# A change to a kernel

A Trainium2 kernel in raw Bass. Each change is traced through the code before it is run; then its result is given, and at the end why.

## The inputs

From the reference program:

~~~python
D_MODEL = 1024
BATCH = 1
SEQ = 512
DEPTH = 1
HEAD_DIM = 64
NSA_HEADS = 8
NSA_KV_GROUPS = 2
NSA_HPG = NSA_HEADS // NSA_KV_GROUPS
CMP_BLOCK = 32
CMP_STRIDE = 16
CMP_HIDDEN = 256
SEL_BLOCK = 64
SEL_TOPK = 16
NSA_WINDOW = 512
Q_BLOCK = 128
FORCE_SCORE = 1e6
DIL_GROUPS = ((128, 1), (512, 4), (2048, 16))
DIL_HPG = 4
DIL_HEADS = DIL_HPG * len(DIL_GROUPS)
DIL_BLOCK = 128
D_FF = -(-8 * D_MODEL // (3 * 256)) * 256
NSA_Q = NSA_HEADS * HEAD_DIM
NSA_KV = 3 * 2 * NSA_KV_GROUPS * HEAD_DIM
NSA_GATE = NSA_HEADS * 3
DIL_QKV = 3 * DIL_HEADS * HEAD_DIM
MERGE_GATE = 2 * D_MODEL
IN_SPLITS = tuple(int(c) for c in np.cumsum([NSA_Q, NSA_KV, NSA_GATE, DIL_QKV]))
D_IN = NSA_Q + NSA_KV + NSA_GATE + DIL_QKV + MERGE_GATE
NSA_OUT = NSA_HEADS * HEAD_DIM
DIL_OUT = DIL_HPG * HEAD_DIM
N_ALIBI = NSA_HEADS + DIL_HEADS
EPS = 1e-6
NEG_INF = -1e30
TINY = 1e-30
kernel_name = "hybrid_nsa_dilated_alibi_trunk"
_drawn_inputs = setup_inputs
def setup_inputs(seed: int = 0) -> dict:
    key = jax.random.key(seed)
    ks = jax.random.split(key, 16)
    def nrm(k, shape, fan):
        return jax.random.normal(k, shape, jnp.float32) * (fan ** -0.5)
    def gain(k, shape):
        return 1.0 + 0.01 * jax.random.normal(k, shape, jnp.float32)
    return {
        "x": jax.random.normal(ks[0], (BATCH, SEQ, D_MODEL), jnp.float32),
        "norm_mix": gain(ks[1], (DEPTH, D_MODEL)),
        "w_in": nrm(ks[2], (DEPTH, D_MODEL, D_IN), D_MODEL),
        "pe_k": 0.1 * jax.random.normal(ks[3], (DEPTH, CMP_BLOCK, HEAD_DIM), jnp.float32),
        "pe_v": 0.1 * jax.random.normal(ks[4], (DEPTH, CMP_BLOCK, HEAD_DIM), jnp.float32),
        "w_ck1": nrm(ks[5], (DEPTH, CMP_BLOCK * HEAD_DIM, CMP_HIDDEN), CMP_BLOCK * HEAD_DIM),
        "w_ck2": nrm(ks[6], (DEPTH, CMP_HIDDEN, HEAD_DIM), CMP_HIDDEN),
        "w_cv1": nrm(ks[7], (DEPTH, CMP_BLOCK * HEAD_DIM, CMP_HIDDEN), CMP_BLOCK * HEAD_DIM),
        "w_cv2": nrm(ks[8], (DEPTH, CMP_HIDDEN, HEAD_DIM), CMP_HIDDEN),
        "w_up_nsa": nrm(ks[9], (DEPTH, NSA_OUT, D_MODEL), NSA_OUT),
        "w_up_dil": nrm(ks[10], (DEPTH, DIL_OUT, D_MODEL), DIL_OUT),
        "w_out": nrm(ks[11], (DEPTH, D_MODEL, D_MODEL), D_MODEL),
        "norm_ffn": gain(ks[12], (DEPTH, D_MODEL)),
        "w_ffn_in": nrm(ks[13], (DEPTH, D_MODEL, 2 * D_FF), D_MODEL),
        "w_ffn_out": nrm(ks[14], (DEPTH, D_FF, D_MODEL), D_FF),
        "norm_final": gain(ks[15], (D_MODEL,)),
    }
def setup_inputs(seed=0):
    import zlib
    import numpy as np
    out = dict(_drawn_inputs(seed))
    spreads = {}
    factors = {'norm_mix': 8.0, 'pe_k': 8.0, 'pe_v': 10.514, 'norm_ffn': 33.077, 'norm_final': 32.717}
    for name, (base, spread) in spreads.items():
        noise = np.random.default_rng([zlib.crc32(name.encode()), seed]).standard_normal(out[name].shape)
        drawn = base * np.exp(spread * noise) if base else spread * noise
        out[name] = __import__('jax').numpy.asarray(drawn.astype(out[name].dtype))
    for name, factor in factors.items():
        out[name] = (out[name] * factor).astype(out[name].dtype)
    return out
~~~

## The kernel

This version passes the check below. Parts that the changes do not touch are left out, as marked.

~~~python
from contextlib import ExitStack
import concourse.bass as bass
from concourse import mybir
F32 = mybir.dt.float32
F32R = mybir.dt.float32r
I32 = mybir.dt.int32
ALU = mybir.AluOpType
ACT = mybir.ActivationFunctionType
AX = mybir.AxisListType
P = 128
D = 1024
S = 512
KC = D // P
TT = S // P
HD = 64
# ... lines 16 to 18 left out
FF = 2816
FT = FF // P
CMP = 32
PP = 16
# ... lines 23 to 32 left out
VA_N = 280
U_CMP, U_QB, U_KB, U_VB, U_QA, U_KA, U_VA, U_GM, U_UP, U_WO, U_IN, U_OUT = 0, 1, 4, 7, 10, 12, 13, 14, 22, 26, 30, 52
N_UNITS = U_OUT + FT // 2
SLOT = KC * VA_N
# ... lines 37 to 40 left out
S_PLACE = [(1, 384), (2, 0), (1, 0), (0, 0)]
K_OFF = [0, 512, 1024, 896]
K_PLACE = [(3, 0), (4, 0), (5, 0), (4, 384)]
T_CUTS = [(0, 512), (512, 1024), (1024, 1280)]
B_OFF = [0, 128, 384, 640]
B_PLACE = [(1, 256), (0, 0), (0, 256), (1, 0)]
# ... lines 47 to 113 left out
TILE_BANK = {}
# ... lines 115 to 134 left out
def trunk(nc, x, norm_mix, w_in, pe_k, pe_v, w_ck1, w_ck2, w_cv1, w_cv2, w_up_nsa, w_up_dil,
          w_out, norm_ffn, w_ffn_in, w_ffn_out, norm_final, out, scratch):
    with ExitStack() as ctx:
        def sem(name):
            return ctx.enter_context(nc.semaphore(name))
        def at(name, shape, offset, dt=F32):
            return nc.alloc_sbuf_tensor_at(name, [P, *shape], dt, offset=offset)
        A = BASE
        E = A + 32768
        Fo = E + 26624
        B = Fo + 10240
        C = B + 6 * 4 * SLOT
        Dd = C + 16384
        G = Dd + 36864
        H = G + 4 * 4400
        nhi, nlo = (at(f"n_{k}", [KC, S], A + o, F32R) for k, o in (("hi", 0), ("lo", 16384)))
        raw = [at(f"w_raw{i}", [SLOT], B + 4 * SLOT * i) for i in range(2)]
        whi = [at(f"w_hi{i}", [SLOT], B + 4 * SLOT * (2 + i), F32R) for i in range(2)]
        wlo = [at(f"w_lo{i}", [SLOT], B + 4 * SLOT * (4 + i), F32R) for i in range(2)]
# ... lines 154 to 164 left out
        blk = [at(f"blk_{k}", [PP, 2, CMP], E + 4096 * i) for i, k in enumerate("kv")]
# ... lines 166 to 178 left out
        ident = at("ident", [P], G)
# ... lines 180 to 189 left out
        w2k = at("w2k", [2, 2, HD], G + 13056)
        w2v = at("w2v", [2, HD], G + 14080)
        crows = at("crows", [P], G + 14592)
        cvec = at("cvec", [48], G + 15104)
        gate = at("gate", [TT, NH * 3], G + 15296)
        st = at("st", [4, 8], G + 15680)
        ust = at("ust", [2, 4, TT], G + 15808)
        cst = at("cst", [2, 32], G + 15936)
        dm = at("dm", [NG, TT, 4], G + 16192)
        tok = at("tok", [TT, 2, 4], G + 16416)
        dmx = at("dmx", [3, TT, 2], G + 16544)
        de = at("de", [NG, TT, 2], G + 16640)
        dz = at("dz", [NG, TT, 2], G + 16736)
# ... lines 203 to 208 stand in the diff
        yb = at("yb", [2, S], H + 8192)
        sc = at("cmp_p", [TT, NH, CMP], H)
        th = at("tanh_h", [4 * 2 * CMP], H + 4096)
        mhi, mlo = nhi, nlo
        x2 = at("x2", [TT, D], C)
        hhi, hlo = (at(f"h_{k}", [KC, S], Dd + o, F32R) for k, o in (("hi", 0), ("lo", 16384)))
        mt = at("merge_tmp", [2, 3, S], Fo - 2048)
        actt = at("act_t", [FT, S], A)
# ... lines 217 to 219 left out
        gfin = at("gfin", [D], G + 512)
        sq = at("square", [D], H)
        gs = at("gate_scaled", [2, S], H + 4096)
        xg = at("xg", [TT, D], Dd)
        ps = [ctx.enter_context(nc.psum_tensor(f"bank{i}", [P, 512], F32)) for i in range(8)]
        x_in = [sem(f"x_in{i}") for i in range(TT)]
        rows_in, w2_in, gfin_in, x2_in = sem("rows_in"), sem("w2_in"), sem("gfin_in"), sem("x2_in")
        wck_in = [sem("wck_k_in"), sem("wck_v_in")]
        raw_full = [sem("raw_full0"), sem("raw_full1")]
        hi_done, lo_done, w_used = sem("hi_done"), sem("lo_done"), sem("w_used")
        pool_step, consts_ready = sem("pool_step"), sem("consts_ready")
        dve_step = sem("dve_step")
# ... lines 232 to 242 stand in the diff
        ds_ready, ds_max, ds_exp, dstat_out, dstat_in, de_sub, de_exp, dw_ready, dw_out, dw_in = (
            sem(k) for k in ("ds_ready", "ds_max", "ds_exp", "dstat_out", "dstat_in", "de_sub", "de_exp",
                             "dw_ready", "dw_out", "dw_in"))
        dp_ready, dt_ready, dt_evac_act, dt_evac_dve, do_ready, do_evac = (
            sem(k) for k in ("dp_ready", "dt_ready", "dt_evac_act", "dt_evac_dve", "do_ready", "do_evac"))
        cs_ready, cs_added, cs_sub, cs_exp, cp_ready, ct_ready, ct_evac = (
            sem(k) for k in ("cs_ready", "cs_added", "cs_sub", "cs_exp", "cp_ready", "ct_ready", "ct_evac"))
        gate_tanh, gate_ready = sem("gate_tanh"), sem("gate_ready")
        s_ready, s_max, s_exp, p_ready, t_ready, t_hi, t_lo, o_ready, y_half, y_evac = (
            sem(k) for k in ("s_ready", "s_max", "s_exp", "p_ready", "t_ready", "t_hi", "t_lo",
                             "o_ready", "y_half", "y_evac"))
        q_hi, q_lo, k_hi, k_lo, v_hi, v_lo = (sem(k) for k in ("q_hi", "q_lo", "k_hi", "k_lo", "v_hi", "v_lo"))
        y_hi, y_lo = sem("y_hi"), sem("y_lo")
        ab_ready, m_sum, m_hi, m_lo = (sem(k) for k in ("ab_ready", "m_sum", "m_hi", "m_lo"))
        wo_ready, x2_sum, x2_ss, h_turned, h_hi, h_lo = (
            sem(k) for k in ("wo_ready", "x2_sum", "x2_ss", "h_turned", "h_hi", "h_lo"))
        gu_ready, g_scaled, gu_tanh, gt_mul, gu_free = (
            sem(k) for k in ("gu_ready", "g_scaled", "gu_tanh", "gt_mul", "gu_free"))
        a_hi, a_lo, fo_ready, x3_sum, x3_ss, fin_ready, out_done = (
            sem(k) for k in ("a_hi", "a_lo", "fo_ready", "x3_sum", "x3_ss", "fin_ready", "out_done"))
        xg_ready, r3_ready, last_ready = (sem(k) for k in ("xg_ready", "r3_ready", "last_ready"))
        def slot_view(ring, u, k, n):
            return ring[u % 2][:, 0:k * n].rearrange("p (k n) -> p k n", k=k)
        def unit_used(u):
            if u == U_CMP:
                return cmp_tile_ready, 2
# ... lines 269 to 272 left out
            if u < U_IN - 1:
                return w_used, u - U_WO + 1
            return wo_ready, 2 * TT
        def rows_of(g):
            return slice(HD * g, HD * g + HD)
# ... lines 278 to 283 stand in the diff
            w_in_v = w_in[0].rearrange("(k p) n -> p k n", p=P)
            def load(u):
                if u >= 2:
                    sp_.wait_ge(lo_done, u - 1)
                full = raw_full[u % 2]
                if u < U_UP:
                    dst = slot_view(raw, u, KC, VA_N if u == U_VA else 256)
                    if U_QA <= u < U_KA:
                        cuts = [(128 * h + HD * t, 128 * h + HD * t + HD, C_Q + 256 * t + 128 * (u - U_QA) + HD * h)
# ... lines 293 to 297 left out
                    else:
                        c = C_KC if u == U_CMP else C_QB + 256 * (u - U_QB) if u < U_QA else C_GM + 256 * (u - U_GM)
                        for k in (4,) if u == U_CMP else (0, 4):
                            sp_.dma_start(dst[:, k:k + 4, :], w_in_v[:, k:k + 4, c:c + 256]).then_inc(full, 16)
                        return
                    for a, b, c in cuts:
                        sp_.dma_start(dst[:, :, a:b], w_in_v[:, :, c:c + b - a]).then_inc(full, 16)
                elif u < U_WO:
                    cols = slice(256 * (u - U_UP), 256 * (u - U_UP) + 256)
                    dst = slot_view(raw, u, 6, 256)
                    for t in range(2):
                        src = w_up_nsa[0, 256 * t:256 * t + 256, cols].rearrange("(j d) n -> d j n", d=HD)
                        sp_.dma_start(dst[HD * t:HD * t + HD, 0:4, :], src).then_inc(full, 16)
                    src = w_up_dil[0, :, cols].rearrange("(t p) n -> p t n", p=P)
                    sp_.dma_start(dst[:, 4:6, :], src).then_inc(full, 16)
                else:
                    dst = slot_view(raw, u, 2, D)
                    for k in range(2):
                        r = 256 * (u - U_WO) + P * k if u < U_IN else 256 * (u - U_OUT) + P * k
                        w = w_out if u < U_IN else w_ffn_out
                        sp_.dma_start(dst[:, k, :], w[0, r:r + P, :]).then_inc(full, 16)
# ... lines 319 to 324 left out
            def dil_merge(half):
                sp_.wait_ge(ds_exp, 6 * half + 6)
                for g in (1, 2):
                    d = scratch[half][g - 1]
                    sp_.dma_start(d.rearrange("(p r) e -> p r e", r=4), dm[:, g, :, :]).then_inc(dstat_out, 16)
                sp_.wait_ge(dstat_out, 32 * half + 32)
                for g in (1, 2):
                    sp_.dma_start(tok[:, :, g - 1, :],
                                  scratch[half][g - 1].rearrange("(i p) e -> p i e", p=P)).then_inc(dstat_in, 16)
                sp_.wait_ge(dw_ready, half + 1)
                for g in (1, 2):
                    sp_.dma_start(scratch[half][g + 1].rearrange("(i p) e -> p i e", p=P),
                                  dw[:, g, :, :]).then_inc(dw_out, 16)
                sp_.wait_ge(dw_out, 32 * half + 32)
# ... lines 339 to 353 stand in the diff
                sp_.dma_start(w2k[:, :, r, :], w_ck2[0].rearrange("(m p) d -> p m d", p=P)).then_inc(w2_in, 16)
            sp_.dma_start(w2v[:], w_cv2[0].rearrange("(m p) d -> p m d", p=P)).then_inc(w2_in, 16)
            def permute_rows(g):
                sp_.wait_ge(tile_evac_act, evac_count(LAST_TILE[U_VB + g]))
                sp_.dma_start(v_rows[g - 1].rearrange("(i p) n -> p i n", p=P), vnat[g - 1][:]).then_inc(v_rows_out[g - 1], 16)
                sp_.wait_ge(v_rows_out[g - 1], 16)
                sp_.dma_start(vb[:, g, :, :], v_rows[g - 1].rearrange("(t r) n -> t r n", r=4)).then_inc(v_rows_in[g - 1], 16)
            for job, n in SCHEDULE:
                if job == "tile" and n and TILES[n][1] == 0:
                    load(TILES[n][0] + 2)
                    if TILES[n][0] in (U_VB + 2, U_VB + 3):
                        permute_rows(TILES[n][0] - U_VB - 1)
# ... lines 366 to 370 left out
            sp_.dma_start(gfin[:], norm_final.partition_broadcast(P)).then_inc(gfin_in, 16)
            for u in range(U_UP + 2, U_IN):
                load(u)
            gt_v = w_ffn_in[0].rearrange("(k p) n -> p k n", p=P)
            def load_in(s, j, count):
                sp_.wait_ge(lo_done, count)
                dst = slot_view(raw, s, KC, 256)
                for half in range(2):
                    sp_.dma_start(dst[:, :, P * half:P * half + P],
# ... lines 380 to 386 stand in the diff
            with sp_.Fori(0, FT // 4) as i:
                for s in range(2):
                    sp_.wait_ge(lo_done, i * 2 + (U_OUT + s - 1))
                    dst = slot_view(raw, s, 2, D)
                    for k in range(2):
                        sp_.dma_start(dst[:, k, :], w_ffn_out[0, bass.ds((i * 2 + s) * 256 + P * k, P), :]
# ... lines 393 to 402 left out
        def _(pool):
            steps = [0]
            def link(ins):
                steps[0] += 1
                ins.then_inc(pool_step, 1)
                pool.wait_ge(pool_step, steps[0])
            link(pool.memset(ident[:], 0.0))
            pool.affine_select(out=ident[:], in_=ident[:], compare_op=ALU.not_equal, fill=1.0, base=0,
                               pattern=[[-1, P]], channel_multiplier=1).then_inc(consts_ready, 1)
            pool.iota(dist[:], [[-1, S]], base=384, channel_multiplier=1).then_inc(consts_ready, 1)
            link(pool.memset(cmask[:], 0.0))
            link(pool.affine_select(out=cmask[:], in_=cmask[:], compare_op=ALU.is_ge, fill=NEG, base=384,
                                    pattern=[[-1, S]], channel_multiplier=1))
            pool.affine_select(out=mask0[:], in_=cmask[:, 256:512], compare_op=ALU.is_ge, fill=NEG, base=0,
                               pattern=[[1, 256]], channel_multiplier=-1).then_inc(consts_ready, 1)
            pool.iota(distc[:], [[P, TT], [-16, CMP]], base=-31, channel_multiplier=1).then_inc(consts_ready, 1)
# ... lines 419 to 424 stand in the diff
                                   ALU.subtract).then_inc(m_lo, 1)
            pool.wait_ge(gfin_in, 16)
            pool.wait_ge(h_lo, 2 * TT)
            for t in range(3):
                pool.wait_ge(x3_sum, 2 * t + 2)
                pool.tensor_tensor(xg[:, t, :], x2[:, t, :], gfin[:], ALU.mult).then_inc(xg_ready, 1)
        @block.scalar
        def _(act):
            def split_hi(u):
# ... lines 434 to 437 left out
                act.copy(whi[u % 2][:, 0:n], raw[u % 2][:, 0:n]).then_inc(hi_done, 1)
            for row, src in ((0, norm_mix[0]), (8, norm_ffn[0])):
                act.dma_start(crows[row:row + 8, :], src.rearrange("(a b) -> a b", b=P)).then_inc(rows_in, 16)
            for row, src in ((16, pe_k), (32, pe_v)):
                act.dma_start(crows[row:row + PP, :],
                              src[0].rearrange("(a two) d -> a (two d)", two=2)).then_inc(rows_in, 16)
            act.wait_ge(first_raw, 16)
            act.copy(whi[0][:, 0:1024], raw[0][:, 0:1024]).then_inc(first_hi, 1)
            for t in range(TT):
# ... lines 447 to 449 left out
                act.activation(xsq[:, t % 2, :], xs[:, t, :], ACT.Square,
                               accum_out=st[:, 0, t:t + 1]).then_inc(ss_ready, 1)
            act.wait_ge(cvec_ready, 1)
            def turned_hi(k):
                act.wait_ge(n_turned, k + 1)
                act.activation(nhi[:, k, :], ps[k % 4][:], ACT.Copy, scale=cvec[:, k:k + 1]).then_inc(n_hi, 1)
# ... lines 456 to 458 left out
            act.copy(whi[0][:, 1024:2048], raw[0][:, 1024:2048]).then_inc(hi_done, 1)
            for k in range(5, KC):
                turned_hi(k)
            def tile(n):
# ... lines 463 to 466 left out
                    return
                b = ps[TILE_BANK[n]]
                if u >= U_GM:
                    act.wait_ge(tile_evac_dve, evac_count(n))
                    f = 2 * (u - U_GM) + a
# ... lines 472 to 477 stand in the diff
                            act.wait_ge(v_rows_in[1], 16)
                    dst = va[:, a, :] if u == U_VA else vb[:, 0, a, :] if u == U_VB else vnat[u - U_VB - 1][:, a, :]
                    act.activation(dst, b[:, 0:256], ACT.Copy, scale=st[:, 3, a:a + 1]).then_inc(tile_evac_act, 1)
            def cmp_hidden():
                act.wait_ge(h_ready, 1)
                act.activation(th[:], ps[2][:, 0:256], ACT.Tanh, scale=0.5).then_inc(h_tanh, 1)
# ... lines 484 to 503 left out
            for job, n in SCHEDULE:
# ... lines 505 to 529 left out
                elif job == "split_q":
# ... lines 531 to 534 left out
                    rows = rows_of(n // 4)
                    act.copy(qst[n % 2][rows, :], qa[rows, n % 4, :]).then_inc(q_hi, 1)
# ... lines 537 to 544 left out
                elif job == "split_v":
# ... lines 546 to 549 left out
                    act.copy(vst[n % 2][:, :, HD:2 * HD], v_columns(n % 2, n // 2)).then_inc(v_hi, 1)
# ... lines 551 to 564 left out
                elif job == "out" and n % 2:
# ... lines 566 to 568 left out
                    act.copy(ytmp[0:HD, :], ps[6][HD:P, :]).then_inc(y_half, 1)
# ... lines 570 to 578 left out
            for t in range(TT):
# ... lines 580 to 585 left out
                for v in ((), (0,), (), (1, 2, 3))[t]:
# ... lines 587 to 589 left out
                    act.activation(sq[:], x2[:, v, :], ACT.Square, accum_out=st[:, 1, v:v + 1]).then_inc(x2_ss, 1)
            def ffn_in(i, s):
                o = 1 - s
                act.wait_ge(raw_full[o], i * 32 + (raw_count(U_IN + 1 + s)))
                act.wait_ge(gu_ready, i * 2 + (s + 1))
                act.copy(whi[o][:, 0:2048], raw[o][:, 0:2048]).then_inc(hi_done, 1)
# ... lines 596 to 608 left out
            act.wait_ge(gu_free, 24)
            with act.Fori(0, FT // 4) as i:
                for s in range(2):
# ... lines 612 to 615 left out
                    act.copy(whi[o][:, 0:2048], raw[o][:, 0:2048]).then_inc(hi_done, 1)
            def square(t):
# ... lines 618 to 620 left out
                act.activation(sq[:], x2[:, t, :], ACT.Square, accum_out=st[:, 2, t:t + 1]).then_inc(x3_ss, 1)
            def final_scale(t):
                act.wait_ge(xg_ready, t + 1)
                act.wait_ge(r3_ready, t // 2 + 1)
                act.activation(xg[:, t, :], xg[:, t, :], ACT.Copy, scale=st[:, 3, t:t + 1]).then_inc(fin_ready, 1)
# ... lines 626 to 633 left out
        def _(dve):
            steps = [0]
            def link(ins):
                steps[0] += 1
                ins.then_inc(dve_step, 1)
                dve.wait_ge(dve_step, steps[0])
            def split_lo(u):
                dve.wait_ge(hi_done, u + 1)
                n = unit_parts(u)[1]
                dve.tensor_tensor(wlo[u % 2][:, 0:n], raw[u % 2][:, 0:n], whi[u % 2][:, 0:n].bitcast(F32),
                                  ALU.subtract).then_inc(lo_done, 1)
            def rsqrt(ss, v, y, t1, done=None):
                link(dve.tensor_scalar(v, ss, 1.0 / D, EPS, ALU.mult, ALU.add))
                link(dve.tensor_scalar(t1.bitcast(I32), v.bitcast(I32), 1, None, ALU.logical_shift_right))
                link(dve.tensor_scalar(y.bitcast(I32), t1.bitcast(I32), -1.0, float(0x5F3759DF), ALU.mult, ALU.add))
                for step in range(3):
                    link(dve.tensor_tensor(t1, y, y, ALU.mult))
                    link(dve.scalar_tensor_tensor(out=t1, in0=t1, scalar=-0.5, in1=v, op0=ALU.mult, op1=ALU.mult))
                    last = dve.scalar_tensor_tensor(out=y, in0=t1, scalar=1.5, in1=y, op0=ALU.add, op1=ALU.mult)
                    if done and step == 2:
                        last.then_inc(done[0], 1)
# ... lines 655 to 660 stand in the diff
            dve.wait_ge(first_hi, 1)
            dve.tensor_tensor(wlo[0][:, 0:1024], raw[0][:, 0:1024], whi[0][:, 0:1024].bitcast(F32),
                              ALU.subtract).then_inc(first_lo, 1)
            for k in range(KC):
                dve.wait_ge(n_hi, k + 1)
                dve.scalar_tensor_tensor(out=nlo[:, k, :], in0=ps[k % 4][:], scalar=cvec[:, k:k + 1],
                                         in1=nhi[:, k, :].bitcast(F32), op0=ALU.mult, op1=ALU.subtract).then_inc(n_lo, 1)
                if k == 4:
                    dve.wait_ge(hi_done, 1)
                    dve.tensor_tensor(wlo[0][:, 1024:2048], raw[0][:, 1024:2048], whi[0][:, 1024:2048].bitcast(F32),
# ... lines 671 to 677 stand in the diff
                        out=lo[:, k, P * t:P * t + P], in0=bank[:, P * (k % 4):P * (k % 4) + P],
                        scalar=gain[:, k:k + 1], in1=hi[:, k, P * t:P * t + P].bitcast(F32),
                        op0=ALU.mult, op1=ALU.subtract)
                ins.then_inc(done, 1)
            def dil_bias():
                dve.wait_ge(consts_ready, 5)
                m2i = mask2[:].bitcast(I32)
                link(dve.tensor_scalar(m2i, dist[:, 384:512], 3, None, ALU.bitwise_and))
                link(dve.tensor_scalar(mask2[:], m2i, 0.0, NEG, ALU.is_gt, ALU.mult))
                link(dve.tensor_tensor(mask2[:], mask2[:], cmask[:, 384:512], ALU.add))
                for h in range(4):
                    for g, (a, b, mask) in enumerate(((0, 256, mask0[:]), (256, 384, cmask[:, 384:512]), (384, 512, mask2[:]))):
                        ins = dve.scalar_tensor_tensor(
                            out=dbias[:, h, a:b], in0=dist[:, 512 - (b - a):512],
                            scalar=-SLOPE_DIL[g][h] * min(DIL[g], 4), in1=mask, op0=ALU.mult, op1=ALU.add)
                link(ins)
            def cmp_bias():
                for h in range(NH):
                    ins = dve.scalar_tensor_tensor(out=cbias[:, :, h, :], in0=distc[:], scalar=-SLOPE_NSA[h],
                                                   in1=maskc[:], op0=ALU.mult, op1=ALU.add)
                link(ins)
            def nsa_bias(h):
                link(dve.scalar_tensor_tensor(out=nbias[:, h % 2, :], in0=dist[:], scalar=-SLOPE_NSA[h],
                                              in1=cmask[:], op0=ALU.mult, op1=ALU.add))
            def tile(n):
                u, a = TILES[n]
                if a == 0:
# ... lines 705 to 726 stand in the diff
                elif not by_act(n):
                    dve.wait_ge(tile_ready, n - 1)
                    src, row = ps[TILE_BANK[n]][:], rrow[:]
                    if u < U_VB:
                        g = (u - U_QB) % 3
                        dst = (qb if u < U_KB else kb)[:, 2 * g + a, :]
                        if g:
                            dst = dst.rearrange("p (r t) -> p r t", r=4)
                            src, row = (v.rearrange("p (t r) -> p r t", r=4) for v in (src, row))
                    elif u < U_KA:
                        dst = qa[:, 2 * (u - U_QA) + a, :]
                    elif u == U_KA:
                        if a == 0:
                            dve.wait_ge(v_rows_in[0], 16)
                        dst = ka[:, a, :]
                    else:
                        dst = gm[:, 2 * (u - U_GM) + a, :]
# ... lines 744 to 749 stand in the diff
                                         in1=ps[2][:, 0:256], op0=ALU.add, op1=ALU.mult).then_inc(hs_ready, 1)
                dil_bias()
            def cmp_kv():
                link(dve.memset(kc[:], 0.0))
                link(dve.memset(vc[:], 0.0))
                dve.wait_ge(kv_ready, 1)
                for g in range(2):
                    rows, cols = slice(HD * g, HD * g + HD), slice(CMP * g, CMP * g + CMP)
                    ins = dve.tensor_scalar(kc[rows, cols], ps[3][rows, cols], 0.5, None, ALU.mult)
                ins.then_inc(kv_evac, 1)
                dve.wait_ge(kv_ready, 2)
                dve.tensor_scalar(vc[:, :, 0:HD], ps[2][:, 128:256].rearrange("p (g d) -> p g d", g=2), 0.5, None, ALU.mult).then_inc(kv_evac, 1)
# ... lines 762 to 764 left out
            def dil_scores(n):
# ... lines 766 to 771 left out
                for i in range(TT):
                    a, b = dil_cuts(g)[i]
                    bank, c = B_PLACE[i] if g == 0 else (0, P * i)
# ... lines 775 to 821 left out
            def dil_out(n):
# ... lines 823 to 825 left out
                rows = slice(HD * hh, HD * hh + HD)
# ... lines 827 to 830 left out
                else:
                    dve.wait_ge(do_evac, n - 1)
                    yv = y.rearrange("p (t r) -> p r t", r=4)
                    dve.tensor_tensor(yv, o.rearrange("p (r t) -> p r t", r=4), yv, ALU.add).then_inc(do_evac, 1)
            def cmp_scores():
                dve.wait_ge(cs_ready, 1)
                for i in range(TT):
                    dst, bias = (v[:, i].rearrange("p (g j) n -> p j g n", g=2) for v in (sc, cbias))
                    src = ps[i // 2][:, 256 * (i % 2):256 * (i % 2) + 256].rearrange("p (j g n) -> p j g n", j=4, g=2)
# ... lines 840 to 847 left out
            def cmp_scale():
# ... lines 849 to 857 left out
                dve.tensor_tensor(s3, s3, cst[:, 1].unsqueeze(2).to_broadcast([P, 32, CMP]),
                                  ALU.mult).then_inc(cp_ready, 1)
            def split_q(h):
                rows, others = rows_of(h // 4), rows_of(1 - h // 4)
# ... lines 862 to 864 left out
            def split_k(m):
                rows = rows_of(m // 2)
# ... lines 867 to 879 left out
            def scores(n):
# ... lines 881 to 885 left out
                for i in range(TT):
                    bank, c = S_PLACE[i]
# ... lines 888 to 906 left out
            def head_out(h):
                dve.wait_ge(y_half, h + 1)
                dve.tensor_tensor(ya[rows_of(h // 4), h % 4, :], ps[6][0:HD, :], ytmp[0:HD, :], ALU.add).then_inc(y_evac, 1)
            def y_split_lo(part):
                for k in ((0, 1), (2,))[part]:
                    a, b, src = ((4, 6, yb[:]), (0, 3, ya[:, 0:3, :]), (3, 4, ya[:, 3:4, :]))[k]
                    dve.wait_ge(y_hi, k + 1)
                    dve.tensor_tensor(ylo[:, a:b, :], src, yhi[:, a:b, :].bitcast(F32), ALU.subtract).then_inc(y_lo, 1)
# ... lines 915 to 955 left out
            for f in range(KC):
# ... lines 957 to 959 left out
                if f == 0:
                    dve.wait_ge(gm_tanh, 2 * KC)
# ... lines 962 to 968 left out
                dve.tensor_tensor(mt[:, f % 2, 2, :], mt[:, f % 2, 0, :], mt[:, f % 2, 1, :], ALU.add).then_inc(m_sum, 1)
# ... lines 970 to 972 left out
            dve.sem_inc(gu_free, 2)
            dve.sem_inc(gu_tanh, 2)
            dve.wait_ge(x2_in, 16 * TT)
            def residual(t, factor, ready, done):
                for half in range(2):
                    dve.wait_ge(ready, 2 * t + half + 1)
                    q = x2[:, t, 512 * half:512 * half + 512]
                    dve.scalar_tensor_tensor(out=q, in0=ps[2 * t + half][:], scalar=factor, in1=q,
                                             op0=ALU.mult, op1=ALU.add).then_inc(done, 1)
            def h_low(t):
                for half in range(2):
                    dve.wait_ge(h_hi, 2 * t + half + 1)
                    turned_lo(hlo, hhi, ps[2 * t + half], cvec[:, 8:16], t, half, h_lo)
            for t in range(TT):
                residual(t, 0.5, wo_ready, x2_sum)
                if t:
                    h_low(t - 1)
# ... lines 990 to 995 stand in the diff
                dve.wait_ge(hi_done, i * 2 + (U_IN + 2 + s))
                dve.tensor_tensor(wlo[o][:, 0:2048], raw[o][:, 0:2048], whi[o][:, 0:2048].bitcast(F32),
# ... lines 998 to 1004 stand in the diff
                dve.wait_ge(gu_free, i * 2 + (s + 1))
                dve.scalar_tensor_tensor(out=tm[:, s, :], in0=tg[:, s, :], scalar=1.0, in1=gs[:, s, :],
                                         op0=ALU.add, op1=ALU.mult).then_inc(gt_mul, 1)
# ... lines 1008 to 1014 stand in the diff
            for s in range(2):
                ffn_in_lo(FT // 2 - 1, s)
                if s:
                    dve.wait_ge(a_hi, 1)
                    dve.tensor_tensor(alo[:, 0, :, :], actt[:, 0:2, :], ahi[:, 0, :, :].bitcast(F32),
                                      ALU.subtract).then_inc(a_lo, 1)
                ffn_in_act(FT // 2 - 1, s)
            dve.wait_ge(gu_free, 24)
            with dve.Fori(0, FT // 4) as i:
                for s in range(2):
# ... lines 1025 to 1028 left out
                    dve.wait_ge(hi_done, i * 2 + (U_OUT + 2 + s))
                    dve.tensor_tensor(wlo[o][:, 0:2048], raw[o][:, 0:2048], whi[o][:, 0:2048].bitcast(F32),
                                      ALU.subtract).then_inc(lo_done, 1)
            dve.wait_ge(gfin_in, 16)
            dve.wait_ge(h_lo, 2 * TT)
# ... lines 1034 to 1043 left out
            dve.tensor_scalar(xg[:, 3, :], xg[:, 3, :], st[:, 3, 3:4], None, ALU.mult).then_inc(last_ready, 1)
        @block.tensor
        def _(pe):
            def split_product(dst, w, x_, start, stop):
                pe.matmul(dst, w[0], x_[0], start=start, stop=False)
                pe.matmul(dst, w[0], x_[1], start=False, stop=False)
                return pe.matmul(dst, w[1], x_[0], start=False, stop=stop)
# ... lines 1051 to 1055 left out
            pe.wait_ge(consts_ready, 1)
            pe.transpose(ps[4][:, 0:48], crows[0:48, :], ident[0:48, 0:48]).then_inc(rows_turned, 1)
            def turn_x(k):
# ... lines 1059 to 1064 left out
                ins.then_inc(n_turned, 1)
# ... lines 1066 to 1070 left out
            def tile(n):
                u, a = TILES[n]
                if a == 0 and n:
                    pe.wait_ge(hi_done, u + 1)
                    pe.wait_ge(lo_done, u + 1)
                bank = TILE_BANK[n]
# ... lines 1077 to 1081 left out
                for k in range(KC):
                    if n == 0:
                        if k % 4 == 0:
                            pe.wait_ge(lo_done if k else first_lo, 1)
# ... lines 1086 to 1088 left out
                    if natural:
                        cols = VA_N if u == U_VA else 256
                        ins = split_product(ps[bank][:, 0:cols], [v[:, k, P * a:P * a + P] for v in (nhi, nlo)],
                                            [v[:, k, :] for v in w], k == 0, k == KC - 1)
                    else:
                        wk = [v[:, k, P * a:P * a + P] for v in w]
                        ins = split_product(ps[bank][:], wk, (nhi[:, k, :], nlo[:, k, :]), k == 0, k == KC - 1)
                ins.then_inc(cmp_tile_ready if u == U_CMP else tile_ready, 1)
# ... lines 1097 to 1103 stand in the diff
                            ins = pe.matmul(o, wck[kv][:, q, P * m:P * m + P], blk[kv][:, q].rearrange("p g c -> p (g c)"),
                                            start=(q == 0), stop=(q == PP - 1))
                ins.then_inc(h_ready, 1)
            def cmp_kv():
                pe.wait_ge(w2_in, 48)
                pe.wait_ge(hs_ready, 1)
# ... lines 1110 to 1120 left out
            def dil_scores(n):
# ... lines 1122 to 1126 left out
                rows = slice(HD * hh, HD * hh + HD)
                q, k = qb[rows, 2 * g + t, :], kb[rows, 2 * g + t, :]
                for i in range(TT):
                    lo = P * (i - 1) if g == 0 and i else P * i
                    bank, c = B_PLACE[i] if g == 0 else (0, P * i)
# ... lines 1132 to 1137 left out
            def dil_turn(n):
# ... lines 1139 to 1146 left out
                if g == 0:
                    for j in range(TT):
                        bank, c = ps[2 + j // 2], 256 * (j % 2)
# ... lines 1150 to 1160 left out
            def dil_out(n):
# ... lines 1162 to 1168 left out
                rows = slice(HD * hh, HD * hh + HD)
# ... lines 1170 to 1193 left out
            def scores(n):
# ... lines 1195 to 1201 left out
                for i in range(TT):
                    bank, c = S_PLACE[i]
# ... lines 1204 to 1208 left out
            def turn(n):
# ... lines 1210 to 1214 left out
                for js in ((0,), (1, 3), (2,)):
                    for j in js:
                        bank, c = K_PLACE[j]
# ... lines 1218 to 1222 left out
            def out_(n):
# ... lines 1224 to 1231 left out
                    pe.matmul(o[:], vc[CMP * j:CMP * j + CMP, g, :], pc_t[CMP * j:CMP * j + CMP, g, :],
                              start=True, stop=False)
                pe.wait_ge(t_lo, 3 * n + 3)
                pe.wait_ge(v_lo, 2 * g + b + 1)
                for k in range(TT):
                    for c, p_ in ((0, pthi), (HD, ptlo)):
# ... lines 1238 to 1246 stand in the diff
                    cmp_kv()
                elif job == "dil_scores":
                    dil_scores(n)
                elif job == "dil_turn":
                    dil_turn(n)
# ... lines 1252 to 1263 left out
            for f in range(KC):
# ... lines 1265 to 1267 left out
                if f % 2 == 0:
                    pe.wait_ge(hi_done, u + 1)
                    pe.wait_ge(lo_done, u + 1)
# ... lines 1271 to 1303 left out
            for c in range(4):
                pe.wait_ge(m_hi, 2 * c + 2)
                pe.wait_ge(m_lo, 2 * c + 2)
                pe.wait_ge(hi_done, U_WO + c + 1)
                pe.wait_ge(lo_done, U_WO + c + 1)
                if c == 0:
                    w_out_unit(c, (2, 3))
                    pe.wait_ge(m_sum, KC)
                ins = w_out_unit(c, range(2 if c == 0 else TT), turn_x2 if c == 3 else None)
                if c < 3:
                    ins.then_inc(w_used, 1)
# ... lines 1315 to 1332 stand in the diff
            pe.wait_ge(hi_done, U_OUT + 1)
            pe.wait_ge(lo_done, U_OUT + 1)
            pe.wait_ge(a_lo, 1)
            ffn_out(0, (2, 3), True, False)
            pe.wait_ge(gu_free, 24)
            ffn_out(0, (0, 1), True, False).then_inc(w_used, 1)
            pe.wait_ge(hi_done, U_OUT + 2)
            pe.wait_ge(lo_done, U_OUT + 2)
            pe.wait_ge(a_lo, 2)
            ffn_out(1, range(TT), False, False).then_inc(w_used, 1)
            with pe.Fori(1, FT // 4) as i:
                for s in range(2):
                    pe.wait_ge(hi_done, i * 2 + (U_OUT + s + 1))
                    pe.wait_ge(lo_done, i * 2 + (U_OUT + s + 1))
                    pe.wait_ge(a_lo, i * 2 + (s + 1))
                    ffn_out(s, range(TT), False, False).then_inc(w_used, 1)
            pe.wait_ge(hi_done, N_UNITS)
            pe.wait_ge(lo_done, N_UNITS)
            pe.wait_ge(a_lo, FT // 2)
# ... lines 1352 to 1378 left out
~~~

## The check

Each version is built for the chip and then run in the instruction-level simulator with its race detector on. The run must end, and the outputs must be finite and agree with the reference within bounds. A version can fail by a data race, a semaphore race, a deadlock, NaN or inf, wrong values, a read of memory that it has not written, or a refusal by the build. The simulator fills memory that was never written with NaN and refuses most reads of bytes that still belong to an earlier tile.

## Change 1, to the kernel above

~~~diff
--- before.py
+++ after.py
@@ -203,6 +203,8 @@
         dw = at("dw", [NG, TT, 2], G + 16832)
         dwl = at("dwl", [2, TT, 2], G + 16928)
         rrow = at("rrow", [S], H + 12288)
+        rdiag = at("r_diag", [TT, P], H + 8192)
+        ones = at("ones", [P], H + 10240)
         rhalf = at("rhalf", [2, TT], H + 14368)
         ctmp = at("cmp_tmp", [2, S], Fo)
         ya = at("ya", [4, S], H)
@@ -232,11 +234,14 @@
         rows_turned, cvec_ready = sem("rows_turned"), sem("cvec_ready")
         ss_ready, n_turned, n_hi, n_lo = (sem(k) for k in ("ss_ready", "n_turned", "n_hi", "n_lo"))
         first_raw, first_hi, first_lo = (sem(k) for k in ("first_raw", "first_hi", "first_lo"))
-        r_ready, r_out, r_in = (sem(k) for k in ("r_ready", "r_out", "r_in"))
+        r_ready, rdiag_ready, r_spread, rrow_ready, ones_ready = (
+            sem(k) for k in ("r_ready", "rdiag_ready", "r_spread", "rrow_ready", "ones_ready"))
+        cmp_tile_evac, rhalf_ready = sem("cmp_tile_evac"), sem("rhalf_ready")
         tile_ready, tile_evac_act, tile_evac_dve = (sem(k) for k in ("tile_ready", "tile_evac_act", "tile_evac_dve"))
         gm_tanh = sem("gm_tanh")
-        cmp_tile_ready, blk_ready, h_ready, h_tanh, hs_ready = (
-            sem(k) for k in ("cmp_tile_ready", "blk_ready", "h_ready", "h_tanh", "hs_ready"))
+        cmp_tile_ready, blk_zeroed, blk_same, blk_cross, h_ready, h_tanh, hs_ready = (
+            sem(k) for k in ("cmp_tile_ready", "blk_zeroed", "blk_same", "blk_cross", "h_ready",
+                              "h_tanh", "hs_ready"))
         kv_ready, kv_evac = sem("kv_ready"), sem("kv_evac")
         v_rows_out = [sem("v_rows1_out"), sem("v_rows2_out")]
         v_rows_in = [sem("v_rows1_in"), sem("v_rows2_in")]
@@ -278,6 +283,15 @@
         def v_columns(b, g):
             return va[:, :, 128 * b + HD * g:128 * b + HD * g + HD]
         v_rows = [nc.dram_tensor(f"v_rows{g}", (S, 256), F32, kind="Internal").ap() for g in (1, 2)]
+        def blk_part(eng, a, g, s):
+            rows = slice(HD * s, HD * s + HD)
+            src = ctmp[HD * g:HD * g + HD, a, :].rearrange("p (s q c) -> p s q c", s=2, q=8)[:, s]
+            code = cvec[rows, 16 + PP * a:32 + PP * a].rearrange("p (b q) -> p b q", q=8)
+            for b in range(2):
+                ins = eng.tensor_tensor(
+                    blk[a][rows, 8 * b:8 * b + 8, g, 0:31], src[:, :, b:b + 31],
+                    code[:, b, :].unsqueeze(2).to_broadcast([HD, 8, 31]), ALU.add)
+            return ins
         block = ctx.enter_context(nc.Block())
         @block.sync
         def _(sp_):
@@ -339,15 +353,7 @@
                 for g in (1, 2):
                     sp_.dma_start(dwl[:, g - 1, :, :],
                                   scratch[half][g + 1].rearrange("(p r) e -> p r e", r=4)).then_inc(dw_in, 16)
-            def spread_r(norm):
-                sp_.wait_ge(r_ready, norm + 1)
-                flat = scratch[2][norm]
-                sp_.dma_start(flat.rearrange("(t p) -> p t", p=P), st[:, 3, 0:4],
-                              allow_slow_non_contiguous=True).then_inc(r_out, 16)
-                sp_.wait_ge(r_out, 16 * norm + 16)
-                sp_.dma_start(rrow[:], flat.partition_broadcast(P)).then_inc(r_in, 16)
             load(2)
-            spread_r(0)
             for kv, w in enumerate((w_ck1, w_cv1)):
                 sp_.dma_start(wck[kv][:], w[0].rearrange("(a p) n -> p a n", p=P)).then_inc(wck_in[kv], 16)
             for r in range(2):
@@ -380,7 +386,6 @@
                                   gt_v[:, :, bass.ds(j * P + FF * half, P)]).then_inc(raw_full[s], 16)
             for s in range(2):
                 load_in(s, s, U_IN + s - 1)
-            spread_r(1)
             with sp_.Fori(1, FT // 2) as i:
                 for s in range(2):
                     load_in(s, i * 2 + s, i * 2 + (U_IN + s - 1))
@@ -419,6 +424,16 @@
             link(pool.memset(maskc[:], 0.0))
             pool.affine_select(out=maskc[:], in_=maskc[:], compare_op=ALU.is_ge, fill=NEG, base=-31,
                                pattern=[[P, TT], [-16, CMP]], channel_multiplier=1).then_inc(consts_ready, 1)
+            pool.memset(ones[:], 1.0).then_inc(ones_ready, 1)
+            pool.wait_ge(n_turned, KC)
+            pool.memset(blk[0][:], 0.0).then_inc(blk_zeroed, 1)
+            pool.memset(blk[1][:], 0.0).then_inc(blk_zeroed, 1)
+            pool.wait_ge(blk_zeroed, 2)
+            for a in range(2):
+                pool.wait_ge(cmp_tile_evac, a + 1)
+                for g in range(2):
+                    ins = blk_part(pool, a, g, g)
+                ins.then_inc(blk_same, 1)
             for f in range(KC):
                 pool.wait_ge(m_hi, f + 1)
                 pool.tensor_tensor(mlo[:, f, :], mt[:, f % 2, 2, :], mhi[:, f, :].bitcast(F32),
@@ -472,6 +487,8 @@
                     act.activation(gm[:, f, :], gm[:, f, :], ACT.Tanh, scale=0.5).then_inc(gm_tanh, 1)
                 elif by_act(n):
                     act.wait_ge(tile_ready, n - 1)
+                    if u == U_VB and a == 0:
+                        act.wait_ge(rhalf_ready, 1)
                     if u == U_VA:
                         act.activation(gate[:, a, :], b[:, 256:VA_N], ACT.Tanh, scale=rhalf[:, 0, a:a + 1]).then_inc(gate_tanh, 1)
                         if a == 0:
@@ -655,6 +672,14 @@
                         dve.wait_ge(*done)
                     else:
                         link(last)
+            def r_diagonal(norm):
+                ins = dve.tensor_tensor(rdiag[:], ident[:].unsqueeze(1).to_broadcast([P, TT, P]),
+                                        st[:, 3, 0:4].unsqueeze(2).to_broadcast([P, TT, P]), ALU.mult)
+                ins.then_inc(rdiag_ready, 1)
+            def spread_r(norm, bank):
+                dve.wait_ge(r_spread, norm + 1)
+                dve.tensor_copy(rrow[:], ps[bank][:]).then_inc(rrow_ready, 1)
+                dve.wait_ge(rrow_ready, norm + 1)
             dve.wait_ge(rows_turned, 1)
             dve.tensor_copy(cvec[:], ps[4][:, 0:48]).then_inc(cvec_ready, 1)
             dve.wait_ge(cvec_ready, 1)
@@ -671,7 +696,9 @@
                                       ALU.subtract).then_inc(lo_done, 1)
             dve.wait_ge(ss_ready, TT)
             rsqrt(st[:, 0, 0:4], st[:, 0, 4:8], st[:, 3, 0:4], st[:, 3, 4:8], (r_ready, 1))
-            dve.tensor_scalar(rhalf[:, 0, :], st[:, 3, 0:4], 0.5, None, ALU.mult)
+            dve.wait_ge(consts_ready, 1)
+            r_diagonal(0)
+            dve.tensor_scalar(rhalf[:, 0, :], st[:, 3, 0:4], 0.5, None, ALU.mult).then_inc(rhalf_ready, 1)
             def turned_lo(lo, hi, bank, gain, t, half, done):
                 for k in range(4 * half, 4 * half + 4):
                     ins = dve.scalar_tensor_tensor(
@@ -705,22 +732,11 @@
                     split_lo(u + 1)
                 if u == U_CMP:
                     if a == 0:
-                        link(dve.memset(blk[0][:], 0.0))
-                        link(dve.memset(blk[1][:], 0.0))
+                        spread_r(0, 0)
                     dve.wait_ge(cmp_tile_ready, a + 1)
-                    if a == 0:
-                        dve.wait_ge(r_in, 16)
-                    link(dve.tensor_tensor(ctmp[:, a, :], ps[4 + a][:], rrow[:], ALU.mult))
-                    for g in range(2):
-                        for s in range(2):
-                            rows = slice(HD * s, HD * s + HD)
-                            src = ctmp[HD * g:HD * g + HD, a, :].rearrange("p (c q s) -> p s q c", q=8, s=2)[:, s]
-                            code = cvec[rows, 16 + PP * a:32 + PP * a].rearrange("p (b q) -> p b q", q=8)
-                            for b in range(2):
-                                ins = dve.tensor_tensor(
-                                    blk[a][rows, 8 * b:8 * b + 8, g, 0:31], src[:, :, b:b + 31],
-                                    code[:, b, :].unsqueeze(2).to_broadcast([HD, 8, 31]), ALU.add)
-                    ins.then_inc(blk_ready, 1)
+                    dst = ctmp[:, a, :].rearrange("p (s q c) -> p c q s", s=2, q=8)
+                    src, row = (v.rearrange("p (c q s) -> p c q s", q=8, s=2) for v in (ps[4 + a][:], rrow[:]))
+                    dve.tensor_tensor(dst, src, row, ALU.mult).then_inc(cmp_tile_evac, 1)
                 elif u == U_VA:
                     dve.wait_ge(gate_tanh, a + 1)
                     dve.tensor_scalar(gate[:, a, :], gate[:, a, :], 0.5, 0.5, ALU.mult, ALU.add).then_inc(gate_ready, 1)
@@ -744,6 +760,13 @@
                     scale = QSCALE if u < U_KB or U_QA <= u < U_KA else 1.0
                     dve.scalar_tensor_tensor(out=dst, in0=src, scalar=scale, in1=row,
                                              op0=ALU.mult, op1=ALU.mult).then_inc(tile_evac_dve, 1)
+                    if u == U_QB:
+                        if a == 0:
+                            dve.wait_ge(blk_zeroed, 2)
+                            dve.wait_ge(cmp_tile_evac, 2)
+                        for g in range(2):
+                            ins = blk_part(dve, a, g, 1 - g)
+                        ins.then_inc(blk_cross, 1)
             def cmp_hidden():
                 dve.wait_ge(h_tanh, 1)
                 dve.scalar_tensor_tensor(out=hs[:].rearrange("p a b -> p (a b)"), in0=th[:], scalar=1.0,
@@ -990,6 +1013,7 @@
             h_low(TT - 1)
             dve.wait_ge(x2_ss, TT)
             rsqrt(st[:, 1, 0:4], st[:, 1, 4:8], st[:, 3, 0:4], st[:, 3, 4:8], (r_ready, 2))
+            r_diagonal(1)
             link(dve.tensor_scalar(rhalf[:, 1, :], st[:, 3, 0:4], 0.5, None, ALU.mult))
             def ffn_in_lo(i, s):
                 o = 1 - s
@@ -998,7 +1022,6 @@
                                   ALU.subtract).then_inc(lo_done, 1)
             def ffn_in_act(i, s):
                 dve.wait_ge(gu_ready, i * 2 + (s + 2))
-                dve.wait_ge(r_in, 32)
                 dve.wait_ge(gu_tanh, i * 2 + (s + 1))
                 dve.tensor_tensor(gs[:, s, :], ps[2 * s][:], rrow[:], ALU.mult).then_inc(g_scaled, 1)
                 dve.wait_ge(gu_tanh, i * 2 + (s + 3))
@@ -1008,7 +1031,12 @@
                 dve.wait_ge(gt_mul, i * 2 + (s + 3))
                 dve.tensor_tensor(actt[:, i * 2 + s, :], ps[2 * s + 1][:], tm[:, s, :],
                                   ALU.mult).then_inc(gu_free, 1)
-            with dve.Fori(0, FT // 2 - 1) as i:
+            ffn_in_lo(0, 0)
+            spread_r(1, 4)
+            ffn_in_act(0, 0)
+            ffn_in_lo(0, 1)
+            ffn_in_act(0, 1)
+            with dve.Fori(1, FT // 2 - 1) as i:
                 for s in range(2):
                     ffn_in_lo(i, s)
                     ffn_in_act(i, s)
@@ -1097,7 +1125,8 @@
             def cmp_hidden():
                 for kv in range(2):
                     pe.wait_ge(wck_in[kv], 16)
-                    pe.wait_ge(blk_ready, kv + 1)
+                    pe.wait_ge(blk_same, kv + 1)
+                    pe.wait_ge(blk_cross, kv + 1)
                     for m in range(2):
                         o = ps[2][:, 64 * (2 * kv + m):64 * (2 * kv + m) + 64]
                         for q in range(PP):
@@ -1238,9 +1267,16 @@
                         ins = pe.matmul(o[:, P * k:], vst[b][:, k, c:c + P], p_[:, K_OFF[k]:K_OFF[k] + P * (TT - k)],
                                         start=False, stop=(b == 1 and k == TT - 1 and c == HD))
                 ins.then_inc(o_ready, 1)
+            def spread_r(norm, bank):
+                pe.wait_ge(rdiag_ready, norm + 1)
+                pe.matmul(ps[bank][:], ones[:], rdiag[:].rearrange("p t q -> p (t q)"),
+                          start=True, stop=True).then_inc(r_spread, 1)
+            pe.wait_ge(ones_ready, 1)
             for job, n in SCHEDULE:
                 if job == "tile":
                     tile(n)
+                    if n == 1:
+                        spread_r(0, 0)
                 elif job == "cmp_hidden":
                     cmp_hidden()
                 elif job == "cmp_kv":
@@ -1315,18 +1351,23 @@
             turn_x2(TT - 1)
             pe.wait_ge(h_lo, 2 * TT - 1)
             pe.sem_inc(gu_ready, 1)
-            with pe.Fori(0, FT // 2) as i:
+            def ffn_in(i, s, first=False):
+                pe.wait_ge(hi_done, i * 2 + (U_IN + s + 1))
+                pe.wait_ge(lo_done, i * 2 + (U_IN + s + 1))
+                pe.wait_ge(gu_free, i * 2 + (s + 1))
+                for half in range(2):
+                    for k in range(KC):
+                        if first and half == 0 and k == 4:
+                            pe.wait_ge(h_lo, 2 * TT)
+                        w = [slot_view(r, s, KC, 256)[:, k, P * half:P * half + P] for r in (whi, wlo)]
+                        ins = split_product(ps[2 * s + half][:], w, (hhi[:, k, :], hlo[:, k, :]), k == 0, k == KC - 1)
+                ins.then_inc(gu_ready, 1)
+            ffn_in(0, 0, True)
+            spread_r(1, 4)
+            ffn_in(0, 1)
+            with pe.Fori(1, FT // 2) as i:
                 for s in range(2):
-                    pe.wait_ge(hi_done, i * 2 + (U_IN + s + 1))
-                    pe.wait_ge(lo_done, i * 2 + (U_IN + s + 1))
-                    pe.wait_ge(gu_free, i * 2 + (s + 1))
-                    for half in range(2):
-                        for k in range(KC):
-                            if s == 0 and half == 0 and k == 4:
-                                pe.wait_ge(h_lo, 2 * TT)
-                            w = [slot_view(r, s, KC, 256)[:, k, P * half:P * half + P] for r in (whi, wlo)]
-                            ins = split_product(ps[2 * s + half][:], w, (hhi[:, k, :], hlo[:, k, :]), k == 0, k == KC - 1)
-                    ins.then_inc(gu_ready, 1)
+                    ffn_in(i, s)
             def ffn_out(s, tiles, first, last):
                 return to_tokens((ahi[:, s], alo[:, s]), [slot_view(r, s, 2, D) for r in (whi, wlo)],
                                  tiles, first, last, fo_ready)
~~~

### Trace

1. The diff in order.
- New SBUF: `rdiag` at H+8192, [4,128] fp32, and `ones` at H+10240, [128] fp32.
- Semaphores: `r_out`, `r_in` and `blk_ready` go. `rdiag_ready`, `r_spread`, `rrow_ready`, `ones_ready`, `cmp_tile_evac`, `rhalf_ready`, `blk_zeroed`, `blk_same` and `blk_cross` come.
- `blk_part` is a helper for a quarter of the `blk` fill.
- SP: both `spread_r` calls (DRAM round trip) go.
- Pool: memset of `ones`, memsets of `blk`, and the same-half `blk_part`.
- ACT: a wait on `rhalf_ready` at the first `U_VB` tile.
- DVE: `r_diagonal`, a new `spread_r`, a new `ctmp` layout, cross-half `blk_part` after the `U_QB` tiles, and the first FFN-in trip peeled.
- PE: the `blk_same`/`blk_cross` waits, a ones-matmul into bank 0 after tile 1 and into bank 4 after `ffn_in(0, 0)`, with the loop peeled.

2. Algebra of the spread. `rdiag[p,t,q] = ident[p,q] * st[p,3,t]`. The matmul gives out[m, 128t+q] = sum over p of ones[p,m]·rdiag[p,t,q] = r[q,t], provided every `ones[p,m]` is 1.0. The output is 512 fp32, 2048 bytes, one bank. Both operands are F32 SBUF, K=128 and M=128. This is legal, and `rrow` gets r of token 128t+q on every partition.

3. First spread, ordering.
- DVE: `rsqrt(..., (r_ready, 1))` ends with a wait on `r_ready`, so `st[:,3]` is complete before `r_diagonal(0)` reads it. `ident` is covered by `dve.wait_ge(consts_ready, 1)`: Pool links the memset, and the first increment comes from the `affine_select` on `ident`.
- PE waits `ones_ready` 1, then `rdiag_ready` 1, and writes bank 0.
- DVE waits `r_spread` 1, copies bank 0 to `rrow`, then waits `rrow_ready` 1 before reading `rrow`.
- Bank 0 last held transposes k=0 and 4. The final DVE read of it feeds `nlo[:,4]`, which tile 0 consumes before the spread; the PE waits for that are in left-out lines.
- Who next takes bank 0 depends on `TILE_BANK`, which is left out. No fault shows in the printed lines.

4. Layout of `ctmp`. The old read was "(c q s) -> s q c"; the write now goes through "(s q c) -> c q s", with 2·8·32 = 512 elements. `blk_part` reads "(s q c)"[:, s], giving [q, c] and columns b to b+30, the same values as before. The s/q/c counts agree, so the fill is equivalent.

5. Ownership of `blk`. Pool zeroes both, increments `blk_zeroed` twice and waits for 2, then writes rows of s=g at plane g. DVE waits `blk_zeroed` 2 and `cmp_tile_evac` 2, then writes rows of s=1-g at plane g.
- g=0: Pool partitions 0–63, DVE 64–127. g=1: reversed. The bytes are disjoint.
- PE waits for `blk_same` and `blk_cross` at kv+1. Each is raised by one engine on the last instruction of its pair.
- Could the earlier instruction of a pair be unfinished? The Trainium skill's GPSIMD page warns that consecutive Pool instructions are not a barrier between Q7 cores. Nothing reads across here within Pool, though, and the increment waits for all cores. On Vector the queue is strict FIFO, and the removed code also put its increment on the last of eight instructions. The count closes: 2 and 2.

6. Deadlock question on this part. `blk_zeroed` needs `n_turned` 8, which needs only x, ACT and DVE. `blk_cross` comes after the `U_QB` evacuations; PE's `cmp_hidden` needs it, and its place in `SCHEDULE` is left out. `cmp_tile_evac` needs DVE's `spread_r(0, 0)`, hence PE after tile 1; tile 1 writes bank 5 and needs no evacuation by then as printed. No cycle is visible.

7. `rhalf_ready` reaches 1 after `rhalf[:,0]` is written, so ACT's reads of `st[:,3]` and `rhalf` are ordered behind it. `r_spread` and `rrow_ready` stand in for the dropped `r_in` dependence.

8. Second spread, liveness of `rdiag` and `ones`. `yb` is at H+8192 with [2,512] fp32, 4096 bytes: H+8192 to H+12288. `rdiag` covers H+8192 to H+10240, which is `yb[:,0,:]`. `ones` covers H+10240 to H+10752, which is `yb[:,1,0:128]`. Is `yb` written between the two spreads, and is `ones` written again?
- `y_split_lo` has `(4, 6, yb[:])`, subtracting all of `yb` into `ylo[:, 4:6, :]`. So both planes, all 512 columns and 128 partitions, must hold the dilated result; `dil_out` accumulates into such rows.
- `rdiag` is rewritten by `r_diagonal(1)` after `yb` is dead, so it is sound.
- `ones` has a single writer under that name: `pool.memset(ones[:], 1.0)` in Pool's constant section. Pool's stream is printed to its end and holds no second memset. The name is new, so an unchanged left-out line cannot fill it by name, and the diff has no other write.
- Other printed tenants of H late in the kernel: `sq` (H to H+4096), `gs` (H+4096 to H+8192), `rrow` (from H+12288) and `rhalf` (from H+14368). None restores 1.0. Left-out lines 217–219 may place more there; they would hold data, not ones.

9. Following the effect. `spread_r(1, 4)` on PE waits `rdiag_ready` 2 and multiplies with `ones[p,m] = yb[p,1,m]`, if nothing else overlaid it. Then `rrow[m, 128t+q] = yb[q,1,m]·r[q,t]` instead of r[q,t]. DVE copies bank 4 to `rrow`, and `ffn_in_act` uses it in `gs = ps[2s]·rrow` for all 22 hidden tiles. The gate product is scaled by attention output that differs per partition. The factor is finite, signed and far from 1, so the FFN residual is wrong at every token. `norm_ffn` carries a factor of about 33, so the FFN branch is not small beside the residual.

10. Would a race or memory check speak first? The first `ones` read precedes `r_spread` 1, which DVE waits on long before the dilated heads. The later `yb` writes come before `y_hi`/`y_lo`, the merge, `m_hi` and the h transposes, all before `ffn_in(0, 0)` on PE. Pool's memset is ordered by `ones_ready`. The bytes were written, so they are not NaN. These are fixed-offset allocations that the kernel aliases deliberately, so no tile release is involved.

11. Remaining places.
- Bank 4 at the second spread: DVE's last read there is `h_low(2)`, covered by `h_lo` 8 inside `ffn_in(0, 0, True)`.
- DVE's copy sits after `ffn_in_lo(0, 0)`, so `lo_done` is not held back.
- PE's peel leaves trips 1 to 21. DVE's peel covers trip 0, the loop 1 to 20, and the old tail 21. Counts match.
- `gu_free` starts at 2, so `ffn_in(0, 0)` passes its wait for 1.

12. The early spread, `blk` split and loop peels trace cleanly. The certain fault on every schedule is the second spread multiplying by `yb` data where 1.0 is needed. The forecast is a run that ends with finite outputs outside the bounds. A refusal of the aliased read is the lesser alternative.

Verdict before the run: it gives wrong values (chance of passing: 4 in 100).

### Result

The version read memory that it had not written, or went out of bounds.

~~~text
RuntimeError: Attempt to read data for sbuf tensor ones_117 (id: 74) accessed memory that's potentially conflicting with
  - yb_121 (line 141, 
~~~

## Trying a fix

Steps 8 and 9 found this fault. `ones_117`, the tensor read, is `ones` at H+10240; `yb_121` is `yb`, whose plane 1 overlies it. The cut message's `line 141` belongs to `yb`. This repair restores 1.0 once `yb` is dead and makes the second matmul wait for it.

~~~diff
--- before.py
+++ after.py
@@ -441,4 +441,5 @@
             pool.wait_ge(gfin_in, 16)
             pool.wait_ge(h_lo, 2 * TT)
+            pool.memset(ones[:], 1.0).then_inc(ones_ready, 1)
             for t in range(3):
                 pool.wait_ge(x3_sum, 2 * t + 2)
@@ -1269,4 +1270,5 @@
                 ins.then_inc(o_ready, 1)
             def spread_r(norm, bank):
+                pe.wait_ge(ones_ready, norm + 1)
                 pe.wait_ge(rdiag_ready, norm + 1)
                 pe.matmul(ps[bank][:], ones[:], rdiag[:].rearrange("p t q -> p (t q)"),
~~~

Pool refills `ones` after `h_lo` reaches 8, when the merge has consumed `yb`, and PE waits for `ones_ready` 2. PE's `ffn_in(0, 0, True)` already needs the same `h_lo` count, so no cycle appears; `gfin_in` is requested well before. A left-out late tenant of H+10240 could still collide, but the tanh output likely comes only after `rrow`. Another hidden fault in the rest of the change is the larger risk. Chance of passing: 85 in 100.

The patched version passed the check.

The run confirms that `ones` holds 1.0 under its own name at its second read; the patched version was not run on a chip. The patch cures the fault and keeps the whole change. PE's second spread now also waits for a second memset on Pool, which stands behind Pool's wait on `gfin_in`. The forecast's remark about a late tenant of H+10240 is a guess at left-out lines. The printed lines show no other place to mend.

## Why change 1 failed

The deciding rule is in the check's text: most reads of bytes that another tile has since taken are refused. Before the change the spread needed no tile of ones: `rrow` was filled both times by a DRAM round trip from `st`. The message names no instruction, but the patch that passed refills `ones` only ahead of the second spread and leaves the first as it was, so the refused read is the second spread's.

A chip would give wrong values too (not run): by the code, `rrow` would be built from attention values instead of 1.0.

The trace in hindsight. Steps 8 and 9 found the overlap and followed its effect correctly. Step 10 chose the wrong outcome: "These are fixed-offset allocations that the kernel aliases deliberately, so no tile release is involved." It assumed that ownership is checked only where tiles are released. The check refuses by the bytes' last owner, and a write under another name had changed it. `rdiag`, by contrast, is written again under its own name before its second read. Step 12 then ranked the refusal as the lesser alternative, although the refused read comes before any output exists.

A smaller error stands in step 5: each `blk_same` or `blk_cross` increment follows four instructions, two `g` by two `b`, not a pair; the conclusion survives. Step 11 miscounts the trips: `FT` is 2816 // 128 = 22, so `FT // 2` is 11. The PE loop after the peel runs trips 1 to 10, the DVE loop runs 1 to 9 and the old tail is trip 10, with two hidden tiles in each trip; the counts still match. Step 6 says that `n_turned` needs only x, ACT and DVE, but it is the PE that raises it, with `ins.then_inc(n_turned, 1)`; no cycle follows from that.

To carry over. When a change adds a constant tile at a fixed offset and reads it in two phases, list every tile whose bytes overlap it and is written between the reads. With no rewrite under the constant's own name, expect this checker to refuse the read before any wrong value reaches an output.
